# Trunk of attention, gated linear recurrence and routed experts over two tiles

A Trainium2 kernel in raw Bass, and a series of changes to it. Each change is traced through the code, then its result is given.

The kernel takes two 128-row tiles through four phases of 128 rows each. In a row, PE multiplies a gathered expert row from `ring` into `acc`, except on rows listed in `VECTOR_ROWS`, while `beside` advances the mixer of the other tile and the routing. In phase 0 the mixer is attention; in phases 1 and 2 it is `hgrn`, run for four head pairs that overlap at a fixed period of rows. Each `hgrn` iteration projects into the two banks of `ab`, builds its scores level by level in `cbank` and `ab[:, 1]` from factors in `hkq` and the two halves of `kq`, merges them into `scT`, and projects the result into `y`. DVE, ACT and PE run the same step numbers from their own programs, and counted semaphores such as `h_factors`, `h_score`, `h_odd` and `h_o` order them.

## The inputs

The reference program's inputs, by name, type and shape:

~~~text
x: float32 [1, 256, 1024]
mixer_norm: float32 [2, 1024]
attn_w_in: float32 [1, 1024, 1536]
attn_sinks: float32 [1, 16]
attn_w_out: float32 [1, 1024, 1024]
hgrn_w_in: float32 [1, 1024, 4096]
hgrn_lb_raw: float32 [1, 1024]
hgrn_out_norm: float32 [1, 128]
hgrn_w_out: float32 [1, 1024, 1024]
ffn_norm: float32 [2, 1024]
peer_w_q: float32 [2, 1024, 2048]
peer_sub_keys: float32 [2, 8, 2, 128, 128]
peer_u: float32 [2, 16384, 1024]
peer_v: float32 [2, 16384, 1024]
final_norm: float32 [1024]
~~~

## The kernel

This version passes the check below. Parts that the changes do not touch are left out, as marked.

~~~python
from contextlib import ExitStack
import numpy as np
import concourse.bass as bass
from concourse import mybir
F32 = mybir.dt.float32
U32 = mybir.dt.uint32
U8 = mybir.dt.uint8
ALU = mybir.AluOpType
ACT = mybir.ActivationFunctionType
AX = mybir.AxisListType.X
P = 128
TILES = 2
D = 1024
KT = D // P
EPS = 1e-6
HALF = 512
ITERS = 4
GQ, HD = 4, 64
QK = (GQ + 1) * HD
AW = (GQ + 2) * HD
AIN = KT * AW
CHUNK = 64
BLOCKED = -3e38
HH = 2
LEVELS = 7
PH, KEYS, TOPK = 8, 128, 16
EXPERTS = KEYS * KEYS
RH = 2
RHC = RH * 2
RING = 8
DIAGS = 4
PER = PH * TOPK
PHASES = 4
LOWEST = -3.4e38
HEAD = 8
ATTN_HEAD = 2
ATTN_PERIOD = 21
HGRN_PERIOD = 20
MIXED = 105
UNITS = 5
UNIT_HOMES = 3
CHUNKS = 6
FIRST_CHUNK = (0, 2, 3, 4, 5)
HEAD_EXP = (115, 124)
RESIDUAL = 32
class Pair:
    def __init__(self, pe, copy, score, dve, exp):
        self.pe, self.copy, self.score, self.dve, self.exp = pe, copy, score, dve, exp
def spread(*stretches):
    return tuple(q for a, b in stretches for q in range(a, b))
SECOND = (Pair(spread((4, 12)), 12, 13, spread((14, 20), (21, 26)), 22),
          Pair(spread((120, 128)), 0, 1, (3, 5) + spread((8, 12)) + (13, 15, 17, 19, 21), 14),
          Pair(spread((120, 128)), 0, 1, (3, 5) + tuple(range(8, 25, 2)), 17))
THIRD = (Pair(spread((20, 31)), 31, 32, spread((33, 39), (42, 45), (46, 48)), 43),
         Pair(spread((22, 28)), 28, 29, spread((32, 36)) + (37,) + spread((39, 43), (54, 56)), 44),
         Pair(spread((11, 26)), 26, 27, tuple(range(28, 49, 2)), 41))
FOURTH = (Pair(spread((50, 66)), 66, 67, (68,) + spread((70, 73), (75, 81)) + (88,), 85),
          Pair(spread((45, 57)), 57, 58, spread((59, 63)) + (74, 75, 77) + spread((79, 83)), 78),
          Pair(spread((36, 52)), 52, 53, tuple(range(54, 75, 2)), 67))
FIRST_HEAD_ONE = spread((3, 9)) + (10,)
HEAD_DVE = {0: tuple(range(111, 118)), 1: (118, 119, 120, 122, 123, 125, 126)}
class InOrder:
    def __init__(self, engine, done):
        self.engine, self.done, self.n = engine, done, 0
    def restart(self):
        self.engine.sem_clear(self.done)
        self.n = 0
    def __call__(self, instruction):
        self.n += 1
        instruction.then_inc(self.done, 1)
        self.engine.wait_ge(self.done, self.n)
def bands(ap, n):
    return ap.rearrange("p (n w) -> p n w", n=n)
def pair_plan(p, unit):
    return (SECOND, THIRD, FOURTH)[unit - 2][(p + 1) // 2]
HGRN_ROWS = (1, 5, 11, 13, 15, 17, 19, 21, 55, 56, 57, 75, 77, 93, 94, 96, 123, 126)
VECTOR_ROWS = ((1, 8, 11, 12, 27, 29, 38, 49, 53, 55, 57, 59, 63, 65, 66, 85, 123, 126), HGRN_ROWS, HGRN_ROWS,
               (1, 4, 6, 8, 10, 12, 14))
def vector_row(n):
    return n % PER in VECTOR_ROWS[n // PER]
def vector_rows(n):
    return sum(vector_row(m) for m in range(n))
def tensor_rows(n):
    return n - vector_rows(n)
def heads_at(tile, i):
    return i if tile == 0 else (3, 0, 1, 2)[i]
def hgrn_out_loads(n):
    return n + 1 if n < ITERS else n
def unit_part(x):
    n, s = x // 4, x % 4
    return ((1, 0), (1, 1), (0, 1), (0, 0))[s] if n == ITERS else (s // 2, s % 2)
def unit_load(x):
    return x if x < 16 else {16: 14, 17: 15, 18: 13}[x] if x < 19 else x - 3
def unit_home(load):
    return load % UNIT_HOMES if load < 16 else (load + 1) % UNIT_HOMES
def loads_into_home(load):
    return sum(unit_home(m) == unit_home(load) for m in range(load + 1))
def factors_before(tile, i):
    per = LEVELS + 1
    return i * per if tile == 0 else ITERS * per + i * (per + 1)
def scores_before(tile, i):
    return (tile * ITERS + i) * (LEVELS + 1)
def trunk(nc, x, cos, sin, masks_attn, masks_hgrn, ident_in, iota_in, gains, mixer_gain, sinks, lb_raw, out_gain,
          attn_in, attn_out, hgrn_in, hgrn_out, route_w, experts, out):
    with ExitStack() as ctx:
        def sb(name, shape, dtype=F32):
            return ctx.enter_context(nc.sbuf_tensor(name, shape, dtype))
        def ps(name, shape):
            return ctx.enter_context(nc.psum_tensor(name, shape, F32))
        def sem(name):
            return ctx.enter_context(nc.semaphore(name))
# ... lines 112 to 178 left out
        part = cut(mix)
        hkq = part(4 * P)
        hk, hq = hkq[:, 0:2 * P], hkq[:, 2 * P:4 * P]
        sufpre = part(4 * P)
        suf, pre = sufpre[:, 0:2 * P], sufpre[:, 2 * P:4 * P]
        kq = bands(part(2 * 4 * P), 2)
        scT = part(2 * P)
        state = bands(part(ITERS * 2 * P), ITERS)
# ... lines 187 to 204 left out
        def rot(n):
            room = rot_head if n < ITERS else rot_slots
            return room[:, 0:QK], room[:, QK:2 * QK]
        def rqk(n):
            return rqk_head[:, n % 2] if n < ITERS else rqk_slots
        def qkT(n):
            return qkT_b if n < ITERS and n % 2 else qkT_a
        def a_on(n):
            return a_on_head if n < ITERS else a_on_slots
        def a_oT(n):
            return a_oT_head if n < ITERS else a_oT_slots
        def in_fours(tile, k):
            return bands(xn[:, tile], HH)[:, :, k * P:(k + 1) * P]
        def sig_q(tile):
            return in_fours(tile, 0)
        def sig_f(tile):
            return in_fours(tile, 1)
        def hv(tile):
            return in_fours(tile, 1)
        def gg(tile):
            return in_fours(tile, 3)
        def k_decayed(tile):
            return in_fours(tile, 0)
        def k_decayedT(tile):
            return in_fours(tile, 2)
        def h_on(tile):
            return in_fours(tile, 0)
        def h_oT(tile):
            return in_fours(tile, 2)
# ... lines 234 to 274 left out
        ROPE = ((cos_t, cos), (sin_t, sin))
        EARLY = ((amask, masks_attn), (sink_t[:], sinks.to_broadcast([P, 4 * GQ])))
        LATE = ((lbr[:], lb_raw), (iota16[:], iota_in.to_broadcast([P, TOPK])), (hmask[:], masks_hgrn),
                (ogain[:], out_gain))
        def win0(g):
            return ring[:, g * AIN:(g + 1) * AIN]
        def wout0(g):
            return wmix[:, g]
        def slot_of(n):
            return (n + 6) % RING
        def ring_groups(k):
            return (1, 2, 2, 3, 4, 4)[k]
        def u_rows(k):
            return ring[:, k * 2 * D:k * 2 * D + D]
        def v_rows(k):
            return ring[:, k * 2 * D + D:(k + 1) * 2 * D]
        def own_tile(p):
            return p % 2
        def norm_at(p, tail):
            return 2 * p + 2 + tail
        def evacuations(p):
            return 2 * p + 1
        def banks0(g):
            return (ab[:, 0], ab[:, 1], cbank[:]) if g % 2 == 0 else (acc[:, 0:HALF], acc[:, HALF:D], rbank[:])
        def ahead_bank(g):
            return (acc[:, 0:HALF], acc[:, HALF:D], rbank[:], cbank[:])[g]
        def heads_of(u):
            return slice(0, 1) if u % UNITS == 0 else slice(1, 2) if u % UNITS == 1 else slice(0, 2)
        def columns_of(u):
            return range(heads_of(u).start * 2, heads_of(u).stop * 2)
        def chunk_of(u, c):
            return (u // UNITS) * CHUNKS + FIRST_CHUNK[u % UNITS] + (c if u % UNITS == 0 else 0)
        def closes_chunk(u, c):
            return u % UNITS == 0 or c == columns_of(u)[-1]
        def opens_chunk(u, c):
            return u % UNITS == 0 or c == columns_of(u)[0]
# ... lines 311 to 316 left out
        def first_head(u):
            return {0: 0, 1: 1, 2: 2, 3: 4, 4: 6}[u % UNITS]
        block = ctx.enter_context(nc.Block())
        @block.sync
        def _(sp):
# ... lines 322 to 355 left out
            for to, of in ROPE:
                sp.dma_start(to, of).then_inc(rope_in, 16)
            half = AIN // 2
            sp.dma_start(win0(0)[:, 0:half], attn_in[0][:, 0:half]).then_inc(wattn0_in[0], 16)
# ... lines 360 to 372 left out
            for to, of in LATE:
                sp.dma_start(to, of).then_inc(late_in, 16)
            load_route(0, 1)
            load_route(0, 2)
# ... lines 377 to 401 left out
        def _(pool):
# ... lines 403 to 407 left out
            for n in range(PHASES * PER):
# ... lines 409 to 422 left out
                if late < 0:
                    pool.indirect_dma_start(
                        out=ring[:, k * 2 * D:(k + 1) * 2 * D], out_offset=None, in_=experts,
                        in_offset=bass.IndirectOffsetOnAxis(ap=idx[:, q:q + 1], axis=0),
                    ).then_inc(slot_in[k], 16)
                else:
                    pool.indirect_dma_start(
                        out=u_rows(k), out_offset=None, in_=half_experts,
                        in_offset=bass.IndirectOffsetOnAxis(ap=late_idx[:, 0, late:late + 1], axis=0),
                    ).then_inc(slot_in[k], 16)
            for j in range(2):
                pool.indirect_dma_start(
                    out=v_rows(slot_of(PHASES * PER - 2 + j)), out_offset=None, in_=half_experts,
                    in_offset=bass.IndirectOffsetOnAxis(ap=late_idx[:, 1, j:j + 1], axis=0),
                ).then_inc(late_v[j], 16)
        @block.scalar
        def _(act):
            link = InOrder(act, act_done)
            def copy(to, of, scale=1.0):
                return act.activation(to, of, ACT.Copy, scale=scale)
            def norm_squares(k, tile):
                act.activation(xn[:, tile], h[:, tile], ACT.Square, accum_out=ss[:]).then_inc(ss_ready, 1)
# ... lines 445 to 475 left out
            def attention(i, r):
                n = ITERS + i
                if r == 13:
                    act.wait_ge(a_qkT_ps, n + 1)
                    copy(qkT(n), ab[:, 1, 0:3 * P]).then_inc(a_qkT, 1)
                elif r == 20:
                    w = 192
                    if i == 0:
                        act.wait_ge(cleared, 1)
                    exps(n, w, lambda g: prob[:, g, 2 * P - w:2 * P], lambda g: prob[:, g, 2 * P - w:2 * P])
                elif r == 24:
                    act.wait_ge(a_pT_ps, ITERS + 2 * i + 1)
                    copy(pT[:, 0:HALF], ab[:, 1]).then_inc(a_pT_act, 1)
                elif r == 32:
                    act.wait_ge(a_oT_ps, n + 1)
                    copy(a_oT(n), bands(ab[:, 0, 256:512], 2)).then_inc(a_oT_ready, 1)
            def hgrn(tile, i, r):
                n = tile * ITERS + i
                if r == 14:
                    if n == 0:
                        act.wait_ge(lb_ready, 1)
                    act.wait_ge(h_proj, 4 * n + 4)
                    act.activation(bands(xn[:, tile], HH)[:, :, 0:2 * P], ab[:, :, 0:2 * P], ACT.Sigmoid)
                    link(act.activation(gg(tile), ab[:, :, 3 * P:4 * P], ACT.Sigmoid))
                    g = heads_at(tile, i)
                    for j in range(HH):
                        last = act.activation(pre[:, j * P:(j + 1) * P], sig_f(tile)[:, j], ACT.Identity,
                                              scale=one_lb[:, g * 2 + j:g * 2 + j + 1], bias=lb[:, g * 2 + j:g * 2 + j + 1])
                    link(last)
                    copy(hv(tile), ab[:, :, 2 * P:3 * P]).then_inc(h_act, 1)
                elif r == 25 and tile == 0:
                    act.wait_ge(h_decayedT_ps, i + 1)
                    copy(k_decayedT(tile), bands(cbank[:, 0:2 * P], HH)).then_inc(h_decayedT, 1)
                elif r == 27:
                    act.wait_ge(h_o, n + 1)
                    for j in range(HH):
                        last = act.activation(h_on(tile)[:, j], cbank[:, 256 + j * P:256 + (j + 1) * P], ACT.Square,
                                              accum_out=hss[:, j:j + 1])
                    last.then_inc(h_sq, 1)
                    if tile == 0:
                        copy(state[:, i], cbank[:, 0:2 * P])
                elif r == 29:
                    act.wait_ge(h_ims, n + 1)
                    act.activation(hrs, him, ACT.Sqrt).then_inc(h_rstd, 1)
                elif r == 32:
                    act.wait_ge(h_oT_ps, n + 1)
                    copy(h_oT(tile), bands(cbank[:, 0:2 * P], HH), scale=ogain[:]).then_inc(h_oT_ready, 1)
# ... lines 523 to 548 left out
            def beside(p, q):
# ... lines 550 to 554 left out
                    norm_sqrt(norm_at(p, 0), rstd[:])
                elif q == 6 and p == 3:
                    act.wait_ge(norm_done, norm_at(3, 0) + 1)
                    copy(mix[:, D:2 * D], y[:]).then_inc(gain_kept, 1)
                elif p == 0 and q < 2:
                    stash_qkv(q + 2)
                elif p == 0 and q == 2:
                    route_copy(1, 2)
                elif p == 0 and q == FIRST_HEAD_ONE[3] + 2:
                    route_exp(1)
                elif q == 85 and p == 0:
                    act.wait_ge(lb_zero, 1)
                    act.activation(lbe[:], lbp[:], ACT.Exp).then_inc(lb_exp, 1)
                for unit in range(2, UNITS):
                    if q == pair_plan(p, unit).copy:
                        route_copy(p * UNITS + unit, 0)
                    elif q == pair_plan(p, unit).exp:
                        route_exp(p * UNITS + unit)
                if p == 3:
                    return
                for i in range(ITERS):
                    if p == 0:
                        attention(i, q - ATTN_HEAD - ATTN_PERIOD * i)
                    else:
                        hgrn(tile, i, q - HEAD - HGRN_PERIOD * i)
                if q == MIXED + 2:
                    act.wait_ge(h_ready, evacuations(p) + 1)
                    norm_squares(norm_at(p, 1), tile)
                elif q == MIXED + 5:
                    norm_sqrt(norm_at(p, 1), rroute[:, tile:tile + 1])
                u = (p + 1) * UNITS
                if q == MIXED + 4:
                    route_copy(u, 0)
                elif q == MIXED + 5:
                    route_copy(u, 1)
                elif q == MIXED + 9:
                    route_copy(u + 1, 2)
                for unit in range(2):
                    if q == HEAD_EXP[unit]:
                        route_exp(u + unit)
            act.dma_start(ident[:], ident_in).then_inc(ident_sem, 16)
            act.dma_start(gainT[:], mixer_gain).then_inc(gainT_in, 16)
            for to, of in EARLY:
                act.dma_start(to, of).then_inc(early_in, 16)
            warm_table(0)
            act.wait_ge(x0_in, 16)
            norm_squares(0, 0)
            norm_sqrt(0, rstd[:])
            v0(0)
# ... lines 604 to 649 left out
        def _(dve):
# ... lines 651 to 662 left out
            def gained(k, side, row, half, source):
                dve.wait_ge(xT_ps, 2 * k + half + 1)
                ks = slice(4 * half, 4 * half + 4)
                dve.tensor_tensor(xTs[:, side, ks], source.rearrange("p (k t) -> p k t", k=4),
                                  gainT[:, row, ks].unsqueeze(2).broadcast_to([P, 4, P]), ALU.mult).then_inc(xT_mix if row < 2 else xT_route, 1)
            def add_up(tile, bank):
                dve.tensor_tensor(h[:, tile], h[:, tile], bank, ALU.add).then_inc(h_ready, 1)
# ... lines 670 to 698 left out
            def weigh(n, bank):
                dve.wait_ge(a_o, n + 1)
                dve.tensor_tensor(a_on(n).rearrange("p c (h d) -> p c h d", h=2), bank[:, 0:GQ * HD].rearrange("p (c h d) -> p c h d", c=2, h=2),
                                  rden[:, n % 2].rearrange("p (c h) -> p c h", c=2).unsqueeze(3).broadcast_to([P, 2, 2, HD]),
                                  ALU.mult).then_inc(a_on_ready, 1)
# ... lines 704 to 713 left out
                shifts(g, g, side)
            def attention(i, r):
                n = ITERS + i
                w = 192
                if r == 8:
                    rotate(n, 1, stash[:, i])
                elif r == 9:
                    rotated(n)
                elif r == 17:
                    dve.wait_ge(a_score, n + 1)
                    for half, bank in ((0, ab[:, 1]), (1, cbank[:])):
                        last = dve.scalar_tensor_tensor(
                            prob[:, half:GQ:2, 2 * P - w:2 * P], bands(bank[:, 0:2 * w], 2),
                            HD ** -0.5, amask[:, 128:320].unsqueeze(1).broadcast_to([P, 2, w]), ALU.mult, ALU.add)
                    link(last)
                elif r == 18:
                    shifts(n, i, prob[:, :, 2 * P - w:2 * P])
                elif r == 22:
                    denominators(n)
                elif r == 25:
                    dve.wait_ge(a_pT_ps, ITERS + 2 * i + 2)
                    dve.tensor_copy(pT[:, HALF:D], cbank[:]).then_inc(a_pT_dve, 1)
                elif r == 29:
                    weigh(n, ab[:, 0])
            def produce(level):
                to = kq[:, level % 2]
                if level == 1:
                    dve.tensor_tensor(to[:, 2 * P:4 * P], hq, pre, ALU.mult).then_inc(h_factors, 1)
                else:
                    dve.tensor_tensor(to, hkq, sufpre, ALU.mult).then_inc(h_factors, 1)
            def extend(tile, i, level):
                dve.wait_ge(h_factors, factors_before(tile, i) + level + 1)
                b = 1 << (level - 1)
                blocks = 2 * P // (2 * b)
                pv = pre.rearrange("p (n two b) -> p n two b", two=2, b=b)
                sv_ = suf.rearrange("p (n two b) -> p n two b", two=2, b=b)
                link(dve.tensor_tensor(sv_[:, :, 0], sv_[:, :, 0], pv[:, :, 1, b - 1:b].broadcast_to([P, blocks, b]), ALU.mult))
                link(dve.tensor_tensor(pv[:, :, 1], pv[:, :, 1], pv[:, :, 0, b - 1:b].broadcast_to([P, blocks, b]), ALU.mult))
            def consume(tile, i, level):
                dve.wait_ge(h_score, scores_before(tile, i) + level + 1)
                side = (cbank[:], ab[:, 1])[level % 2][:, 0:256]
                if level == LEVELS:
                    return dve.tensor_copy(bands(scT, 2)[0:CHUNK, :, CHUNK:P], bands(side, 2)[0:CHUNK, :, CHUNK:P])
                return dve.copy_predicated(bands(scT, 2), hmask[:, level].unsqueeze(1).broadcast_to([P, 2, P]), bands(side, 2))
            def hgrn(tile, i, r):
                n = tile * ITERS + i
                if r == 15:
                    dve.wait_ge(h_act, n + 1)
                    dve.memset(suf, 1.0)
                    dve.tensor_scalar(hk, pre, -1.0, 1.0, ALU.mult, ALU.add)
                    dve.tensor_tensor(bands(hq, HH), ab[:, :, 0:P], sig_q(tile), ALU.mult).then_inc(h_factors, 1)
                    dve.wait_ge(h_factors, factors_before(tile, i) + 1)
                    produce(1)
                    extend(tile, i, 1)
                elif r == 16:
                    dve.tensor_tensor(gg(tile), ab[:, :, 3 * P:4 * P], gg(tile), ALU.mult).then_inc(h_gs, 1)
                elif 17 <= r <= 22:
                    level = r - 15
                    link(consume(tile, i, level - 2))
                    produce(level)
                    extend(tile, i, level)
                elif r == 23:
                    link(consume(tile, i, 6))
                    if tile == 0:
                        dve.tensor_tensor(k_decayed(tile), bands(hk, HH), bands(suf, HH), ALU.mult).then_inc(h_decayed, 1)
                    else:
                        dve.tensor_tensor(kq[:, 0, 2 * P:4 * P], hq, pre, ALU.mult).then_inc(h_factors, 1)
                elif r == 24:
                    consume(tile, i, 7).then_inc(h_odd, 1)
                elif r == 28:
                    dve.wait_ge(h_sq, n + 1)
                    link(dve.tensor_scalar(hms, hss, 1.0 / P, EPS, ALU.mult, ALU.add))
                    dve.reciprocal(him, hms).then_inc(h_ims, 1)
                elif r == 30:
                    dve.wait_ge(h_rstd, n + 1)
                    link(dve.tensor_tensor(h_on(tile), bands(cbank[:, 256:512], 2), hrs.unsqueeze(2).broadcast_to([P, 2, P]), ALU.mult))
                    dve.wait_ge(h_gs, n + 1)
                    dve.tensor_tensor(h_on(tile), h_on(tile), gg(tile), ALU.mult).then_inc(h_on_ready, 1)
# ... lines 792 to 928 left out
            def beside(p, q):
# ... lines 930 to 938 left out
                    norm_scale(norm_at(p, 0), tile, rstd[:], 5)
                elif q == 4 and p:
                    norm_plain(norm_at(p, 0), tile)
                elif q in (6, 7) and p in (1, 2):
                    gained(norm_at(p, 0), 0, 1, q - 6, ab[:, q - 6])
                if p == 0 and q in FIRST_HEAD_ONE:
                    route_head(1, FIRST_HEAD_ONE.index(q))
                if p == 0 and q == 84:
                    dve.tensor_tensor(lbp[:], lbr[:], lbr[:], ALU.subtract).then_inc(lb_zero, 1)
                elif p == 0 and q == 87:
                    dve.wait_ge(lb_exp, 1)
                    link(dve.reciprocal(lbp[:], lbe[:]))
                    link(dve.tensor_tensor(lbe[:], lbe[:], lbp[:], ALU.mult))
                    link(dve.tensor_tensor(lb[:], lbe[:], lbe[:], ALU.subtract))
                    dve.tensor_scalar(one_lb[:], lb[:], -1.0, 1.0, ALU.mult, ALU.add).then_inc(lb_ready, 1)
                for unit in range(2, UNITS):
                    if q in pair_plan(p, unit).dve:
                        route_pair(p * UNITS + unit, pair_plan(p, unit).dve.index(q))
                if p == 3:
                    return
                for i in range(ITERS):
                    if p == 0:
                        attention(i, q - ATTN_HEAD - ATTN_PERIOD * i)
                    else:
                        hgrn(tile, i, q - HEAD - HGRN_PERIOD * i)
                if q == MIXED:
                    if p == 0:
                        dve.wait_ge(a_outproj, 2 * ITERS)
                    else:
                        dve.wait_ge(h_outproj, p * ITERS)
                    add_up(tile, y[:])
                    if p == 0:
                        link(dve.memset(scT, 0.0))
                elif q == MIXED + 2:
                    gained(norm_at(p, 1), 1, 2 + (p + 1) // 2, 0, ab[:, 0])
                    gained(norm_at(p, 1), 1, 2 + (p + 1) // 2, 1, ab[:, 1])
                elif q == MIXED + 4:
                    norm_ims(norm_at(p, 1))
                elif q == MIXED + 5:
                    norm_scale(norm_at(p, 1), tile, rroute[:, tile:tile + 1], p + 2)
                for unit in range(2):
                    if q in HEAD_DVE[unit]:
                        route_head((p + 1) * UNITS + unit, HEAD_DVE[unit].index(q))
            norm_ims(0)
            norm_plain(0, 0)
            dve.wait_ge(gainT_in, 16)
            gained(0, 0, 0, 0, ab[:, 0])
            gained(0, 0, 0, 1, ab[:, 1])
            dve.wait_ge(rope_in, 16 * len(ROPE))
            rope0(0)
            dve.wait_ge(early_in, 16 * len(EARLY))
            rope0(1)
            mask0(0)
            denominators(0)
            mask0(1)
            weigh(0, banks0(0)[2])
            rope0(2)
# ... lines 996 to 1038 left out
            dve.scalar_tensor_tensor(xn[:, 1, HALF:D], acc[:, HALF:D], rstd[:], mix[:, D + HALF:2 * D], ALU.mult, ALU.mult).then_inc(norm_done, 1)
        @block.tensor
        def _(pe):
            def transposes(of, half, to):
                for c in range(4):
                    at_ = (half * 4 + c) * P
                    last = nc.tensor.transpose(to[:, c * P:(c + 1) * P], of[:, at_:at_ + P], ident[:])
                last.then_inc(xT_ps, 1)
            def project_qkv(to, side, w, ks):
                for k in ks:
                    last = nc.tensor.matmul(to[:, 0:AW], xTs[:, side, k], w[:, k * AW:(k + 1) * AW], start=k == 0, stop=k == KT - 1)
                if ks[-1] == KT - 1:
                    last.then_inc(a_proj, 1)
            def transpose_qk(n, bank):
                pe.wait_ge(a_rope, n + 1)
                for c in range(3):
                    last = nc.tensor.transpose(bank[:, c * P:(c + 1) * P], rqk(n)[:, c * P:(c + 1) * P], ident[:])
                last.then_inc(a_qkT_ps, 1)
            def project_out(n, c, j, w):
                last = nc.tensor.matmul(y[:, j * HALF:(j + 1) * HALF], a_oT(n)[:, c],
                                        w[:, c * D + j * HALF:c * D + (j + 1) * HALF], start=n % ITERS == 0 and c == 0, stop=True,
                                        skip_group_check=True)
# ... lines 1061 to 1086 left out
            def s0(g):
# ... lines 1088 to 1090 left out
                for c in range(GQ):
                    rows = slice(c % 2 * HD, c % 2 * HD + HD)
                    last = nc.tensor.matmul(banks0(g)[2 - c % 2][:, c // 2 * P:(c // 2 + 1) * P], qkT(g)[rows, c // 2 * P:(c // 2 + 1) * P],
                                            qkT(g)[rows, 2 * P:3 * P], start=True, stop=True)
                last.then_inc(a_score, 1)
            def pt0(g):
                pe.wait_ge(a_exp, g + 1)
                side = sm[:, g % 2 * HALF:(g % 2 + 1) * HALF]
                for c in range(GQ):
                    last = nc.tensor.transpose(banks0(g)[1][:, c * P:(c + 1) * P], side[:, c * P:(c + 1) * P], ident[:])
                last.then_inc(a_pT_ps, 1)
            def o0(g):
                pe.wait_ge(a_pT_act, g + 1)
                for c in range(GQ):
                    last = nc.tensor.matmul(banks0(g)[2][:, c * HD:(c + 1) * HD], pT_head[:, g % 2 * HALF + c * P:g % 2 * HALF + (c + 1) * P], vA[:, g],
                                            start=True, stop=True)
                last.then_inc(a_o, 1)
            def ot(n, bank):
                pe.wait_ge(a_on_ready, n + 1)
                for c in range(2):
                    last = nc.tensor.transpose(bank[:, 256 + c * P:256 + (c + 1) * P], a_on(n)[:, c], ident[:])
                last.then_inc(a_oT_ps, 1)
            def out0(g, order=((0, 0), (0, 1), (1, 0), (1, 1))):
# ... lines 1114 to 1117 left out
            def attention(i, r):
                n = ITERS + i
                w = 192
                if r == 11:
                    transpose_qk(n, ab[:, 1])
                elif r in (15, 16):
                    pe.wait_ge(a_qkT, n + 1)
                    if i == 0:
                        pe.wait_ge(a_stash, ITERS)
                    for g in range(2 * (r - 15), 2 * (r - 15) + 2):
                        bank = (ab[:, 1], cbank)[g % 2]
                        rows = slice(g % 2 * HD, g % 2 * HD + HD)
                        q = qkT(n)[rows, g // 2 * P:(g // 2 + 1) * P]
                        at_ = g // 2 * w
                        nc.tensor.matmul(bank[:, at_:at_ + CHUNK], q, kA[rows, i], start=True, stop=True)
                        last = nc.tensor.matmul(bank[:, at_ + w - P:at_ + w], q, qkT(n)[rows, 2 * P:3 * P], start=True, stop=True)
                    if r == 16:
                        last.then_inc(a_score, 1)
                elif r in (22, 23):
                    pe.wait_ge(a_exp, n + 1)
                    bank = (ab[:, 1], cbank)[r - 22]
                    for g in range(2 * (r - 22), 2 * (r - 22) + 2):
                        for b in range(2):
                            to = (g % 2 * 2 + b) * P
                            last = nc.tensor.transpose(bank[:, to:to + P], prob[:, g, b * P:(b + 1) * P], ident[:])
                    last.then_inc(a_pT_ps, 1)
                elif r in (27, 28):
                    pe.wait_ge(a_pT_act, n + 1)
                    pe.wait_ge(a_pT_dve, i + 1)
                    for g in range(2 * (r - 27), 2 * (r - 27) + 2):
                        to = ab[:, 0, g * HD:(g + 1) * HD]
                        nc.tensor.matmul(to, pT[:, g * 2 * P:(g * 2 + 1) * P], vA[:, i], start=True, stop=False)
                        last = nc.tensor.matmul(to, pT[:, (g * 2 + 1) * P:(g * 2 + 2) * P], stash[:, i, QK:AW], start=False, stop=True)
                    if r == 28:
                        last.then_inc(a_o, 1)
                elif r == 31:
                    ot(n, ab[:, 0])
                elif 33 <= r < 37:
                    if r == 33:
                        pe.wait_ge(a_oT_ready, n + 1)
                    project_out(n, (r - 33) // 2, (r - 33) % 2, wout0(i))
            def project(n, r):
# ... lines 1160 to 1166 left out
                for u in range(2):
# ... lines 1168 to 1171 left out
                    for c in range(3):
                        for k in range(KT // 2):
# ... lines 1174 to 1179 left out
                            if c < 2:
                                last = nc.tensor.matmul(ab[:, j, c * P:(c + 1) * P], w[:, k, c * P:(c + 1) * P], xTs[:, 0, key],
                                                        start=first, stop=end, skip_group_check=True)
                            else:
                                last = nc.tensor.matmul(ab[:, j, 2 * P:4 * P], xTs[:, 0, key], w[:, k, 2 * P:4 * P],
                                                        start=first, stop=end, skip_group_check=True)
                                if k == KT // 2 - 1:
                                    last.then_inc(h_proj, 1)
            def scores(tile, i, level):
                pe.wait_ge(h_factors, factors_before(tile, i) + level + 1)
                if level == 1:
                    pe.wait_ge(h_gs, tile * ITERS + i + 1)
                for j in range(HH):
                    own = slice(j * P, (j + 1) * P)
                    keys = hk[:, own] if level < 2 else kq[:, level % 2, own]
                    queries = hq[:, own] if level == 0 else kq[:, level % 2, 2 * P + j * P:2 * P + (j + 1) * P]
                    last = nc.tensor.matmul((cbank[:], ab[:, 1])[level % 2][:, own], keys, queries, start=True, stop=True)
                last.then_inc(h_score, 1)
            def hgrn(tile, i, r):
                n = tile * ITERS + i
                if 0 <= r < 14:
                    project(n, r)
                elif 16 <= r <= 23:
                    scores(tile, i, r - 16)
                elif r == 24 and tile == 0:
                    pe.wait_ge(h_decayed, i + 1)
                    for j in range(HH):
                        last = nc.tensor.transpose(cbank[:, j * P:(j + 1) * P], k_decayed(tile)[:, j], ident[:])
                    last.then_inc(h_decayedT_ps, 1)
                elif r == 26:
                    pe.wait_ge(h_odd, n + 1)
                    if tile == 0:
                        pe.wait_ge(h_decayedT, i + 1)
                        for j in range(HH):
                            nc.tensor.matmul(cbank[:, j * P:(j + 1) * P], k_decayedT(tile)[:, j], hv(tile)[:, j], start=True, stop=True)
                    else:
                        pe.wait_ge(h_factors, factors_before(tile, i) + LEVELS + 2)
                    for j in range(HH):
                        own = slice(j * P, (j + 1) * P)
                        to = cbank[:, 256 + j * P:256 + (j + 1) * P]
                        last = nc.tensor.matmul(to, scT[:, own], hv(tile)[:, j], start=True, stop=tile == 0)
                        if tile == 1:
                            last = nc.tensor.matmul(to, kq[:, 0, 2 * P + j * P:2 * P + (j + 1) * P], state[:, heads_at(tile, i), own],
                                                    start=False, stop=True)
                    last.then_inc(h_o, 1)
                elif r == 31:
                    pe.wait_ge(h_on_ready, n + 1)
                    for j in range(HH):
                        last = nc.tensor.transpose(cbank[:, j * P:(j + 1) * P], h_on(tile)[:, j], ident[:])
                    last.then_inc(h_oT_ps, 1)
                elif 33 <= r < 37:
                    c, j = (r - 33) // 2, (r - 33) % 2
                    if r == 33:
                        pe.wait_ge(h_oT_ready, n + 1)
                        pe.wait_ge(whgrn_out_in, 16 * hgrn_out_loads(n))
                    last = nc.tensor.matmul(y[:, j * HALF:(j + 1) * HALF], h_oT(tile)[:, c],
                                            wmix[:, UNIT_HOMES, c * D + j * HALF:c * D + (j + 1) * HALF], start=i == 0 and c == 0, stop=True,
                                            skip_group_check=True)
                    if r == 36:
                        last.then_inc(h_outproj, 1)
            def pair_of(u):
                return max(u % UNITS - 1, 0)
            def weights_of(u):
                return wroute[:, pair_of(u)]
            def broadcast_gain(row):
                for k in range(KT):
                    last = nc.tensor.matmul(y[:, k * P:(k + 1) * P], ident[0:HD, row * KT + k:row * KT + k + 1].broadcast_to([HD, P]),
                                            gain_rows[:], start=True, stop=True, skip_group_check=True)
                last.then_inc(gain_ready, 1)
            def route_project(u, c, ks):
                if ks[0] == 0 and opens_chunk(u, c):
                    route_begin(u, c)
                for k in ks:
                    last = nc.tensor.matmul(bank_of(u, c), weights_of(u)[:, (k * RHC + c) * P:(k * RHC + c + 1) * P], xTs[:, 1, k],
                                            start=k == 0, stop=k == KT - 1)
                if ks[-1] == KT - 1 and closes_chunk(u, c):
# ... lines 1256 to 1269 left out
            def route_scores(u, cs):
                pe.wait_ge(r_qT, chunk_of(u, cs[0]) + 1)
                for c in cs:
                    last = nc.tensor.matmul(bank_of(u, c), rqT[:, c], weights_of(u)[:, (KT * RHC + c) * P:(KT * RHC + c + 1) * P], start=True, stop=True)
                last.then_inc(r_score, 1)
            def pair_projects(p, unit, q):
# ... lines 1276 to 1281 left out
            def foreground(n):
# ... lines 1283 to 1292 left out
                if n == 3 * PER + RESIDUAL:
                    pe.wait_ge(v_added, vector_rows(PHASES * PER))
                    for j in range(2):
                        nc.tensor.matmul(acc[:, j * HALF:(j + 1) * HALF], ident[:], h[:, 1, j * HALF:(j + 1) * HALF],
                                         start=False, stop=True, skip_group_check=True)
                for j in range(2):
                    last = nc.tensor.matmul(acc[:, j * HALF:(j + 1) * HALF], diag[:, m % DIAGS], v_rows(k)[:, j * HALF:(j + 1) * HALF],
                                            start=n % PER == 0, stop=True, skip_group_check=True)
                    if n == PHASES * PER - 1 and j == 0:
                        last.then_inc(half_rows, 1)
                last.then_inc(slots_free, 1)
            def beside(p, q):
                tile = 1 - own_tile(p)
                if p == 0 and q in (1, 2):
                    route_project(1, q + 1, range(KT))
                elif p == 0 and q == 3:
                    route_scores(1, (2, 3))
                if p in (1, 2):
                    if q == 5:
                        pe.wait_ge(norm_done, norm_at(p, 0) + 1)
                    if q in (5, 6):
                        transposes(xn[:, tile], q - 5, ab[:, q - 5])
                    elif q == HEAD:
                        pe.wait_ge(xT_mix, 2 * p + 4)
                for unit in range(2 if p == 0 else 3, UNITS):
                    pair_projects(p, unit, q)
                for unit in range(2, UNITS):
                    if q == pair_plan(p, unit).score:
                        route_scores(p * UNITS + unit, range(RHC))
                if p == 3:
                    if q == 2:
                        broadcast_gain(2)
                    return
                for i in range(ITERS):
                    if p == 0:
                        attention(i, q - ATTN_HEAD - ATTN_PERIOD * i)
                    else:
                        hgrn(tile, i, q - HEAD - HGRN_PERIOD * i)
                u = (p + 1) * UNITS
                if q == MIXED + 2:
                    broadcast_gain((p + 1) // 2)
                if q == MIXED + 1:
                    pe.wait_ge(h_ready, evacuations(p) + 1)
                    transposes(h[:, tile], 0, ab[:, 0])
                    transposes(h[:, tile], 1, ab[:, 1])
                elif q == MIXED + 3:
                    route_project(u, 0, range(KT))
                elif q == MIXED + 4:
                    route_project(u, 1, range(KT))
                elif q == MIXED + 5:
                    route_scores(u, (0,))
                elif q == MIXED + 6:
                    route_scores(u, (1,))
                elif q in (MIXED + 7, MIXED + 8):
                    route_project(u + 1, q - MIXED - 5, range(KT))
                elif q == MIXED + 10:
                    route_scores(u + 1, (2, 3))
                if q >= PER - 8:
                    pair_projects(p + 1, 2, q)
            pe.wait_ge(zeros_ready, 1)
            for _ in range(4):
                nc.tensor.matmul(rbank[:], zeros[:, 0:P], zeros[:, 0:HALF], start=True, stop=True)
            pe.wait_ge(ident_sem, 16)
            pe.wait_ge(norm_done, 1)
# ... lines 1357 to 1414 left out
def shape_constants():
# ... lines 1416 to 1425 left out
    s_, t_ = np.arange(P)[:, None], np.arange(P)[None, :]
    hgrn = [s_ == t_]
    for level in range(LEVELS - 1):
        b = 1 << level
        hgrn.append((s_ // (2 * b) == t_ // (2 * b)) & (s_ % (2 * b) < b) & (t_ % (2 * b) >= b))
    return {
        "cos": np.ascontiguousarray(cos, np.float32), "sin": np.ascontiguousarray(sin, np.float32),
        "masks_attn": attn, "masks_hgrn": np.ascontiguousarray(np.stack(hgrn, 1).astype(np.uint8)),
        "ident_in": np.eye(P, dtype=np.float32), "iota_in": np.arange(TOPK, dtype=np.float32)[None],
    }
def lay_out(a):
    def rows_by_partition(w):
        return w.reshape(-1, P, w.shape[-1]).transpose(1, 0, 2)
# ... lines 1439 to 1457 left out
_ORDER = ["x", "cos", "sin", "masks_attn", "masks_hgrn", "ident_in", "iota_in", "gains", "mixer_gain", "sinks", "lb_raw", "out_gain",
          "attn_in", "attn_out", "hgrn_in", "hgrn_out", "route_w", "experts"]
def kernel(**inputs):
# ... lines 1461 to 1465 left out
    args = [nc.dram_tensor(n, arrays[n].shape, mybir.dt.from_np(arrays[n].dtype), kind="ExternalInput").ap() for n in _ORDER]
    args.append(nc.dram_tensor("out", (TILES, P, D), F32, kind="ExternalOutput").ap())
# ... lines 1468 to 1471 left out
~~~

## The check

Each version is built for the chip and then run in the instruction-level simulator with its race detector on. The run must end, and the outputs must be finite and agree with the reference within bounds. A version can fail by a data race (a PSUM bank conflict among them), a semaphore race, a deadlock, NaN or inf, wrong values, a read of memory that it has not written, or a refusal by the build. The simulator fills memory that was never written with NaN and refuses most reads of bytes that still belong to an earlier tile.

## Change 1, to the kernel above

~~~diff
--- before.py
+++ after.py
@@ -35,7 +35,7 @@
 HEAD = 8
 ATTN_HEAD = 2
 ATTN_PERIOD = 21
-HGRN_PERIOD = 20
+HGRN_PERIOD = 18
 MIXED = 105
 UNITS = 5
 UNIT_HOMES = 3
@@ -52,10 +52,10 @@
           Pair(spread((120, 128)), 0, 1, (3, 5) + spread((8, 12)) + (13, 15, 17, 19, 21), 14),
           Pair(spread((120, 128)), 0, 1, (3, 5) + tuple(range(8, 25, 2)), 17))
 THIRD = (Pair(spread((20, 31)), 31, 32, spread((33, 39), (42, 45), (46, 48)), 43),
-         Pair(spread((22, 28)), 28, 29, spread((32, 36)) + (37,) + spread((39, 43), (54, 56)), 44),
+         Pair(spread((20, 28)), 28, 29, spread((32, 36)) + (37, 39, 40, 52, 53, 55, 57), 42),
          Pair(spread((11, 26)), 26, 27, tuple(range(28, 49, 2)), 41))
 FOURTH = (Pair(spread((50, 66)), 66, 67, (68,) + spread((70, 73), (75, 81)) + (88,), 85),
-          Pair(spread((45, 57)), 57, 58, spread((59, 63)) + (74, 75, 77) + spread((79, 83)), 78),
+          Pair(spread((40, 52)), 52, 53, (58, 70, 71, 73, 75, 76, 78, 81, 82, 84, 87), 80),
           Pair(spread((36, 52)), 52, 53, tuple(range(54, 75, 2)), 67))
 FIRST_HEAD_ONE = spread((3, 9)) + (10,)
 HEAD_DVE = {0: tuple(range(111, 118)), 1: (118, 119, 120, 122, 123, 125, 126)}
@@ -73,7 +73,7 @@
     return ap.rearrange("p (n w) -> p n w", n=n)
 def pair_plan(p, unit):
     return (SECOND, THIRD, FOURTH)[unit - 2][(p + 1) // 2]
-HGRN_ROWS = (1, 5, 11, 13, 15, 17, 19, 21, 55, 56, 57, 75, 77, 93, 94, 96, 123, 126)
+HGRN_ROWS = (1, 5, 11, 13, 15, 17, 19, 21, 35, 53, 56, 71, 123, 126)
 VECTOR_ROWS = ((1, 8, 11, 12, 27, 29, 38, 49, 53, 55, 57, 59, 63, 65, 66, 85, 123, 126), HGRN_ROWS, HGRN_ROWS,
                (1, 4, 6, 8, 10, 12, 14))
 def vector_row(n):
@@ -82,6 +82,10 @@
     return sum(vector_row(m) for m in range(n))
 def tensor_rows(n):
     return n - vector_rows(n)
+STEPS = {r + (0 if r < 15 else min((r - 14) // 2, 6)): r for r in range(40)}
+def hgrn_step(i, q):
+    at_ = q - HEAD - HGRN_PERIOD * i
+    return STEPS.get(at_, -1) if i == ITERS - 1 else at_
 def heads_at(tile, i):
     return i if tile == 0 else (3, 0, 1, 2)[i]
 def hgrn_out_loads(n):
@@ -576,7 +580,7 @@
                     if p == 0:
                         attention(i, q - ATTN_HEAD - ATTN_PERIOD * i)
                     else:
-                        hgrn(tile, i, q - HEAD - HGRN_PERIOD * i)
+                        hgrn(tile, i, hgrn_step(i, q))
                 if q == MIXED + 2:
                     act.wait_ge(h_ready, evacuations(p) + 1)
                     norm_squares(norm_at(p, 1), tile)
@@ -735,12 +739,15 @@
                     dve.tensor_copy(pT[:, HALF:D], cbank[:]).then_inc(a_pT_dve, 1)
                 elif r == 29:
                     weigh(n, ab[:, 0])
+            def needed(of, b):
+                return bass.AP(tensor=of.tensor, offset=of.offset, ap=[list(of.ap[0]), [2 * P + b, 2], [2 * b, P // b], [1, b]])
             def produce(level):
                 to = kq[:, level % 2]
                 if level == 1:
                     dve.tensor_tensor(to[:, 2 * P:4 * P], hq, pre, ALU.mult).then_inc(h_factors, 1)
                 else:
-                    dve.tensor_tensor(to, hkq, sufpre, ALU.mult).then_inc(h_factors, 1)
+                    b = 1 << (level - 1)
+                    dve.tensor_tensor(needed(to, b), needed(hkq, b), needed(sufpre, b), ALU.mult).then_inc(h_factors, 1)
             def extend(tile, i, level):
                 dve.wait_ge(h_factors, factors_before(tile, i) + level + 1)
                 b = 1 << (level - 1)
@@ -960,7 +967,7 @@
                     if p == 0:
                         attention(i, q - ATTN_HEAD - ATTN_PERIOD * i)
                     else:
-                        hgrn(tile, i, q - HEAD - HGRN_PERIOD * i)
+                        hgrn(tile, i, hgrn_step(i, q))
                 if q == MIXED:
                     if p == 0:
                         dve.wait_ge(a_outproj, 2 * ITERS)
@@ -1327,7 +1334,7 @@
                     if p == 0:
                         attention(i, q - ATTN_HEAD - ATTN_PERIOD * i)
                     else:
-                        hgrn(tile, i, q - HEAD - HGRN_PERIOD * i)
+                        hgrn(tile, i, hgrn_step(i, q))
                 u = (p + 1) * UNITS
                 if q == MIXED + 2:
                     broadcast_gain((p + 1) // 2)
~~~

The change shortens HGRN_PERIOD to 18, spreads the last `hgrn` iteration through `hgrn_step`, moves two route plans, replaces the eighteen entries of HGRN_ROWS with fourteen, and has `produce` write only the column blocks that `needed` selects. Two things are to be checked: whether every column of `kq` that `scores` reads has been written, and whether the re-timed steps leave the waits of DVE, ACT and PE free of a cycle.

In the first `hgrn` iteration of phase 1, `produce(2)` has b = 2 and writes `kq[:, 0]` through `needed(to, b)`: key columns 0, 1, 4, 5 and so on, and query columns 258, 259, 262, 263 and so on. That is 256 of 512 columns; the replaced line wrote all. `scores` at level 2 feeds PE every column of that half for both heads and writes `cbank`. Level 1 writes only `kq[:, 1]`, and nothing has yet written `kq[:, 0]` by that name, so columns such as 2, 3, 256 and 257 enter the matmul with whatever `mix` held, the `BLOCKED` entries of `amask` (-3e38) among it. Nonfinite scores land among the 256 columns of `cbank` that `consume(tile, i, 2)` reads.

The scores that are kept would still be right, because `hmask[:, 2]` keeps only s % 4 < 2 with t % 4 >= 2, and each score uses one key column and one query column.

All three engines call `hgrn(tile, i, hgrn_step(i, q))`, and `STEPS` keeps r increasing. Apart from `lb_ready`, which is raised in phase 0, each printed wait in `hgrn` on another of these engines names a producer at a lower r, so these waits close no cycle. The version fails by the nonfinite scores in `cbank`.

Verdict: it produces NaN or inf.

Result: the version produced NaN or inf.

~~~text
NonfiniteError: cbank has 10560 nonfinite elements, 32.2265625%
~~~

## Change 2, to the kernel above

~~~diff
--- before.py
+++ after.py
@@ -35,7 +35,7 @@
 HEAD = 8
 ATTN_HEAD = 2
 ATTN_PERIOD = 21
-HGRN_PERIOD = 20
+HGRN_PERIOD = 18
 MIXED = 105
 UNITS = 5
 UNIT_HOMES = 3
@@ -52,10 +52,10 @@
           Pair(spread((120, 128)), 0, 1, (3, 5) + spread((8, 12)) + (13, 15, 17, 19, 21), 14),
           Pair(spread((120, 128)), 0, 1, (3, 5) + tuple(range(8, 25, 2)), 17))
 THIRD = (Pair(spread((20, 31)), 31, 32, spread((33, 39), (42, 45), (46, 48)), 43),
-         Pair(spread((22, 28)), 28, 29, spread((32, 36)) + (37,) + spread((39, 43), (54, 56)), 44),
+         Pair(spread((20, 28)), 28, 29, spread((32, 36)) + (37, 39, 40, 52, 53, 55, 57), 42),
          Pair(spread((11, 26)), 26, 27, tuple(range(28, 49, 2)), 41))
 FOURTH = (Pair(spread((50, 66)), 66, 67, (68,) + spread((70, 73), (75, 81)) + (88,), 85),
-          Pair(spread((45, 57)), 57, 58, spread((59, 63)) + (74, 75, 77) + spread((79, 83)), 78),
+          Pair(spread((40, 52)), 52, 53, (58, 70, 71, 73, 75, 76, 78, 81, 82, 84, 87), 80),
           Pair(spread((36, 52)), 52, 53, tuple(range(54, 75, 2)), 67))
 FIRST_HEAD_ONE = spread((3, 9)) + (10,)
 HEAD_DVE = {0: tuple(range(111, 118)), 1: (118, 119, 120, 122, 123, 125, 126)}
@@ -82,6 +82,10 @@
     return sum(vector_row(m) for m in range(n))
 def tensor_rows(n):
     return n - vector_rows(n)
+STEPS = {r + (0 if r < 15 else min((r - 14) // 2, 6)): r for r in range(40)}
+def hgrn_step(i, q):
+    at_ = q - HEAD - HGRN_PERIOD * i
+    return STEPS.get(at_, -1) if i == ITERS - 1 else at_
 def heads_at(tile, i):
     return i if tile == 0 else (3, 0, 1, 2)[i]
 def hgrn_out_loads(n):
@@ -576,7 +580,7 @@
                     if p == 0:
                         attention(i, q - ATTN_HEAD - ATTN_PERIOD * i)
                     else:
-                        hgrn(tile, i, q - HEAD - HGRN_PERIOD * i)
+                        hgrn(tile, i, hgrn_step(i, q))
                 if q == MIXED + 2:
                     act.wait_ge(h_ready, evacuations(p) + 1)
                     norm_squares(norm_at(p, 1), tile)
@@ -735,12 +739,15 @@
                     dve.tensor_copy(pT[:, HALF:D], cbank[:]).then_inc(a_pT_dve, 1)
                 elif r == 29:
                     weigh(n, ab[:, 0])
+            def needed(of, b):
+                return bass.AP(tensor=of.tensor, offset=of.offset, ap=[list(of.ap[0]), [2 * P + b, 2], [2 * b, P // b], [1, b]])
             def produce(level):
                 to = kq[:, level % 2]
                 if level == 1:
                     dve.tensor_tensor(to[:, 2 * P:4 * P], hq, pre, ALU.mult).then_inc(h_factors, 1)
                 else:
-                    dve.tensor_tensor(to, hkq, sufpre, ALU.mult).then_inc(h_factors, 1)
+                    b = 1 << (level - 1)
+                    dve.tensor_tensor(needed(to, b), needed(hkq, b), needed(sufpre, b), ALU.mult).then_inc(h_factors, 1)
             def extend(tile, i, level):
                 dve.wait_ge(h_factors, factors_before(tile, i) + level + 1)
                 b = 1 << (level - 1)
@@ -960,7 +967,7 @@
                     if p == 0:
                         attention(i, q - ATTN_HEAD - ATTN_PERIOD * i)
                     else:
-                        hgrn(tile, i, q - HEAD - HGRN_PERIOD * i)
+                        hgrn(tile, i, hgrn_step(i, q))
                 if q == MIXED:
                     if p == 0:
                         dve.wait_ge(a_outproj, 2 * ITERS)
@@ -968,6 +975,7 @@
                         dve.wait_ge(h_outproj, p * ITERS)
                     add_up(tile, y[:])
                     if p == 0:
+                        dve.memset(kq, 0.0)
                         link(dve.memset(scT, 0.0))
                 elif q == MIXED + 2:
                     gained(norm_at(p, 1), 1, 2 + (p + 1) // 2, 0, ab[:, 0])
@@ -1327,7 +1335,7 @@
                     if p == 0:
                         attention(i, q - ATTN_HEAD - ATTN_PERIOD * i)
                     else:
-                        hgrn(tile, i, q - HEAD - HGRN_PERIOD * i)
+                        hgrn(tile, i, hgrn_step(i, q))
                 u = (p + 1) * UNITS
                 if q == MIXED + 2:
                     broadcast_gain((p + 1) // 2)
~~~

The change shortens HGRN_PERIOD to 18, stretches the last `hgrn` iteration through `hgrn_step`, moves two route plans, limits `produce` to the blocks of `needed`, and zeroes `kq` at MIXED of phase 0. Two things are to be checked: whether the memset of `kq` is ordered against all other accesses to those bytes of `mix`, and whether the blocks `needed` selects cover every score that `consume` keeps.

At `MIXED` of phase 0, DVE first passes `dve.wait_ge(a_outproj, 2 * ITERS)`, eight output projections. The last reads `a_oT(7)` behind `pe.wait_ge(a_oT_ready, n + 1)`, so the attention work of PE and ACT is over. `dve.memset(kq, 0.0)` then stands ahead of `link(dve.memset(scT, 0.0))`, which waits for the second memset. The Trainium skill's VectorE page states that one intervening DVE op or a semaphore removes a stale same-engine read. PE's first `kq` read waits on `h_factors`, raised by `produce(1)` in phase 1. The copy to `mix[:, D:2 * D]` belongs to phase 3. On the printed lines the memset is ordered on both sides.

For levels 2 to 6, `hmask` has b = 1 << (level - 1) and keeps s % 2b < b with t % 2b >= b. `needed` takes 128/b key blocks from column 0 and 128/b query blocks from 2P + b, at step 2b: the same columns, ending at 512. Level 7 keeps rows 0:64 and columns 64:128, which b = 64 covers. Level 1 writes every query. The unselected columns are finite, and the masks, or the slice at level 7, drop their scores. At period 18 the next iteration's `r == 14` on ACT shares a row with this one's `r == 32`, which comes first and waits for `h_oT_ps`; the next `r == 16` on PE, which writes `cbank`, comes after the wait for `h_oT_ready` at `r == 33`.

Verdict: it passes the check.

Result: the version passed the check.

## Change 3, on top of change 2

~~~diff
--- before.py
+++ after.py
@@ -73,7 +73,7 @@
     return ap.rearrange("p (n w) -> p n w", n=n)
 def pair_plan(p, unit):
     return (SECOND, THIRD, FOURTH)[unit - 2][(p + 1) // 2]
-HGRN_ROWS = (1, 5, 11, 13, 15, 17, 19, 21, 55, 56, 57, 75, 77, 93, 94, 96, 123, 126)
+HGRN_ROWS = (1, 5, 11, 13, 15, 17, 19, 21, 35, 53, 56, 71, 123, 126)
 VECTOR_ROWS = ((1, 8, 11, 12, 27, 29, 38, 49, 53, 55, 57, 59, 63, 65, 66, 85, 123, 126), HGRN_ROWS, HGRN_ROWS,
                (1, 4, 6, 8, 10, 12, 14))
 def vector_row(n):
@@ -746,8 +746,7 @@
                 if level == 1:
                     dve.tensor_tensor(to[:, 2 * P:4 * P], hq, pre, ALU.mult).then_inc(h_factors, 1)
                 else:
-                    b = 1 << (level - 1)
-                    dve.tensor_tensor(needed(to, b), needed(hkq, b), needed(sufpre, b), ALU.mult).then_inc(h_factors, 1)
+                    dve.tensor_tensor(to, hkq, sufpre, ALU.mult).then_inc(h_factors, 1)
             def extend(tile, i, level):
                 dve.wait_ge(h_factors, factors_before(tile, i) + level + 1)
                 b = 1 << (level - 1)
~~~

The change replaces HGRN_ROWS with a list of fourteen rows and has `produce` multiply all of `hkq` by all of `sufpre` from level 2 on. Two things are to be checked: whether all engines agree, through `vector_row` and `vector_rows`, on who handles each row and what `v_added` reaches, and whether each full write of `kq` comes after `scores` has finished reading that half.

`VECTOR_ROWS` names `HGRN_ROWS` for phases 1 and 2, and `vector_row`, `vector_rows` and `tensor_rows` all derive from that one table. The total is 18 + 14 + 14 + 7 = 53 vector rows. PE's `pe.wait_ge(v_added, vector_rows(PHASES * PER))` asks for 53 at row 3 * 128 + 32 = 416, and the last vector row is 384 + 14 = 398. Split and threshold follow the same table, as before the change.

For levels 3 to 7, `produce(level)` overwrites the half that `scores` read at level - 2. `link(consume(tile, i, level - 2))` stands before it and waits for the `h_score` increment on that level's last matmul; the Trainium skill's TensorE page states that matmuls complete in program order. The read is over.

At level 2, `kq[:, 0]` was last read in the previous iteration: at level 6, awaited at r == 23, and for tile 1 at r == 26. The latter raises `h_o`, ACT then raises `h_sq`, and DVE awaits it at r == 28. The next `produce(2)` comes 35 or 36 rows after that iteration's start. `produce(1)` likewise follows the level 7 wait at r == 24.

Verdict: it passes the check.

Result: the version passed the check.
